# A change to a kernel

A Trainium2 kernel in Tile. Each change is traced through the code before it is run; then its result is given, and at the end why.

## The inputs

From the reference program:

~~~python
D_MODEL = 1024
BATCH = 1
SEQ = 512
DEPTH = 1
CTX_LEN = 256
GRID_W = 64
GLA_HEADS = 4
GLA_DK = 128
GLA_DV = 256
GLA_RANK = 16
GLA_TAU = 16.0
GLA_CHUNK = 64
GLA_QK = GLA_HEADS * GLA_DK
GLA_V = GLA_HEADS * GLA_DV
RET_HEADS = 4
RET_DK = 128
RET_DV = 256
RET_CHUNK = 128
RET_QK = RET_HEADS * RET_DK
RET_V = RET_HEADS * RET_DV
ROPE_BASE = 10000.0
N_GROUPS = 4
EXPERTS_PER_GROUP = 8
N_EXPERTS = N_GROUPS * EXPERTS_PER_GROUP
TOP_K = 2
EXPERT_FF = 256
MOE_BLOCK = 128
NORM_EPS = 1e-6
IN_SPLITS = (GLA_QK, GLA_QK, GLA_V, GLA_V, GLA_RANK, GLA_RANK,
             RET_QK, RET_QK, RET_V, RET_V, D_MODEL, D_MODEL)
IN_WIDTH = sum(IN_SPLITS)
kernel_name = 'hybrid_gla_retention_hmoe_dit_block'
_drawn_inputs = setup_inputs
def setup_inputs(seed: int = 0) -> dict:
    key = jax.random.key(seed)
    ks = jax.random.split(key, 24)
    def nrm(k, shape, scale):
        return jax.random.normal(k, shape, jnp.float32) * scale
    D = D_MODEL
    return {
        'x': nrm(ks[0], (BATCH, SEQ, D), 1.0),
        'c': nrm(ks[1], (BATCH, D), 1.0),
        'ctx': nrm(ks[2], (BATCH, CTX_LEN, D), 1.0),
        'c_ctx': nrm(ks[3], (D,), 1.0),
        'w_ada': nrm(ks[4], (DEPTH, D, 6 * D), D ** -0.5),
        'b_ada': nrm(ks[5], (DEPTH, 6 * D), 0.02),
        'norm_mix': 1.0 + nrm(ks[6], (DEPTH, D), 0.05),
        'norm_ffn': 1.0 + nrm(ks[7], (DEPTH, D), 0.05),
        'w_in': nrm(ks[8], (DEPTH, D, IN_WIDTH), D ** -0.5),
        'gla_lr_w': nrm(ks[9], (DEPTH, 2, GLA_RANK, GLA_QK), GLA_RANK ** -0.5),
        'gla_lr_b': nrm(ks[10], (DEPTH, 2, GLA_QK), 0.1),
        'gla_norm': 1.0 + nrm(ks[11], (DEPTH, GLA_DV), 0.05),
        'w_branch_gla': nrm(ks[12], (DEPTH, GLA_V, D), GLA_V ** -0.5),
        'w_branch_ret': nrm(ks[13], (DEPTH, RET_V, D), RET_V ** -0.5),
        'w_out': nrm(ks[14], (DEPTH, D, D), D ** -0.5),
        'w_router_group': nrm(ks[15], (DEPTH, D, N_GROUPS), D ** -0.5),
        'b_router_group': nrm(ks[16], (DEPTH, N_GROUPS), 0.01),
        'w_router_expert': nrm(ks[17], (DEPTH, D, N_EXPERTS), D ** -0.5),
        'b_router_expert': nrm(ks[18], (DEPTH, N_EXPERTS), 0.01),
        'w_expert_gate': nrm(ks[19], (DEPTH, N_EXPERTS, D, EXPERT_FF), D ** -0.5),
        'w_expert_up': nrm(ks[20], (DEPTH, N_EXPERTS, D, EXPERT_FF), D ** -0.5),
        'w_expert_down': nrm(ks[21], (DEPTH, N_EXPERTS, EXPERT_FF, D), EXPERT_FF ** -0.5),
        'norm_final': 1.0 + nrm(ks[22], (D,), 0.05),
    }
def setup_inputs(seed=0):
    import zlib
    import numpy as np
    out = dict(_drawn_inputs(seed))
    spreads = {}
    factors = {'b_router_group': 5.789, 'b_router_expert': 2.854, 'gla_lr_b': 2.741}
    for name, (base, spread) in spreads.items():
        noise = np.random.default_rng([zlib.crc32(name.encode()), seed]).standard_normal(out[name].shape)
        drawn = base * np.exp(spread * noise) if base else spread * noise
        out[name] = __import__('jax').numpy.asarray(drawn.astype(out[name].dtype))
    for name, factor in factors.items():
        out[name] = (out[name] * factor).astype(out[name].dtype)
    return out
~~~

## The kernel

This version passes the check below. Parts that the changes do not touch are left out, as marked.

~~~python
import math
from contextlib import ExitStack, nullcontext
from functools import partial
import numpy as np
import concourse.bass as bass
import concourse.tile as tile
from concourse import mybir
from concourse._compat import with_exitstack
F32 = mybir.dt.float32
F32R = mybir.dt.float32r
I32 = mybir.dt.int32
U8 = mybir.dt.uint8
U32 = mybir.dt.uint32
AF = mybir.ActivationFunctionType
OP = mybir.AluOpType
PSUM = bass.MemoryType.PSUM
D = 1024
T = 512
TC = 256
NK = 8
H = 4
DK = 128
DV = 256
EPS = 1e-6
# ... lines 25 to 30 stand in the diff
V_C, V_CC, V_NM, V_BA, V_GN, V_LB, V_N, V_N1 = 0, 8, 16, 24, 72, 74, 82, 72
K_ID, K_DM, K_QF, K_QB, K_KD, K_CO, K_SI, K_TR, K_N = 0, 128, 640, 1152, 1664, 1688, 2200, 2712, 2840
# ... lines 33 to 44 stand in the diff
LC = 3
# ... lines 46 to 51 stand in the diff
    k[:, K_ID:K_ID + 128] = np.eye(128)
    hh = np.arange(H, dtype=np.float64)
    lf, lb = np.log1p(-2.0 ** (-5.0 - hh)), np.log1p(-2.0 ** (-5.5 - hh))
    s, t = p[:, None].astype(np.float64), p[None, :].astype(np.float64)
# ... lines 56 to 66 left out
    for i, pos in enumerate((tt // 64, tt % 64)):
# ... lines 68 to 84 left out
def kernel_body(ctx: ExitStack, tc: tile.TileContext, io, dbg=None):
    nc = tc.nc
    dbg = dbg or {}
    sb = ctx.enter_context(tc.tile_pool(name="sb", bufs=1))
    ps = ctx.enter_context(tc.tile_pool(name="ps", bufs=1, space=PSUM))
    dram = ctx.enter_context(tc.tile_pool(name="dram", bufs=1, space=bass.MemoryType.DRAM))
    st_x, st_w = ExitStack(), ExitStack()
    px = st_x.enter_context(tc.tile_pool(name="px", bufs=1, side="right", reuse_waits="tile"))
    pw = st_w.enter_context(tc.tile_pool(name="pw", bufs=1, reuse_waits="tile"))
    def t4(shape, name, dt=F32):
        return sb.tile(shape, dt, name=name, tag="s4", bufs=N4)
    def t2(shape, name, dt=F32):
        return pw.tile(shape, dt, name=name, tag="s2", bufs=N2)
    def t1(shape, name, dt=F32):
        return pw.tile(shape, dt, name=name, tag="s1", bufs=N1)
    def small(n, name, bufs=4):
        return sb.tile([128, n], F32, name=name, bufs=bufs)
    def pj(shape=(128, 512)):
        return ps.tile(list(shape), F32, name="pj", bufs=4)
    def sc(shape=(128, 512)):
        return ps.tile(list(shape), F32, name="sc", bufs=4)
    def rsqrt(var, n, name, eng, half=False, plus=None):
        v, y, a = small(n, name + "v"), small(n, name + "y"), small(n, name + "a")
        if plus is None:
            nc.vector.tensor_scalar(v, var, EPS, None, op0=OP.add)
        else:
            nc.vector.scalar_tensor_tensor(v, var, EPS, plus, op0=OP.add, op1=OP.add)
        nc.vector.tensor_scalar(y.bitcast(I32), v.bitcast(I32), -0.5, float(0x5f3759df), op0=OP.mult, op1=OP.add)
        eng.tensor_scalar(v, v, -0.5, None, op0=OP.mult)
        for _ in range(3):
            if n == 1 and eng is nc.vector:
                eng.scalar_tensor_tensor(a, y, y, v, op0=OP.mult, op1=OP.mult)
            else:
                eng.tensor_mul(a, y, y)
                eng.tensor_mul(a, a, v)
            if eng is nc.vector:
                eng.scalar_tensor_tensor(y, a, 1.5, y, op0=OP.add, op1=OP.mult)
            else:
                eng.tensor_scalar(a, a, 1.5, None, op0=OP.add)
                eng.tensor_mul(y, y, a)
# ... lines 125 to 130 stand in the diff
    vT = sb.tile([128, V_N], F32, name="vT")
    def vectors(parts, a, b):
        vecs = t1([b - a, 128], "vecs")
        for name, at, n, q in parts:
            src = io[name]
            q.dma_start(vecs[at - a:at - a + n], bass.AP(tensor=src.tensor, offset=src.offset, ap=[[128, n], [1, 128]]))
        vp = sc()
        nc.tensor.transpose(vp[:, :b - a], vecs, ident[:b - a, :b - a])
        nc.vector.tensor_copy(vT[:, a:b], vp[:, :b - a])
    xin = [t4([128, D], f"xin{i}") for i in range(6)]
    def load_x(r):
        for i in r:
            src = io["x"][0, 128 * i:128 * (i + 1)] if i < 4 else io["ctx"][0, 128 * (i - 4):128 * (i - 3)]
# ... lines 144 to 177 left out
    last = {}
# ... lines 179 to 193 left out
    nc.vector.tensor_scalar(bsc, vT[:, V_BA + 8:V_BA + 16], 1.0, None, op0=OP.add)
    squares_in(range(2, 6))
    for a, b in ((0, 4), (4, 6)):
        va = small(b - a, f"xva{a}")
        nc.vector.tensor_scalar(va, ss[:, a:b], 1.0 / D, None, op0=OP.mult)
        rs = rsqrt(va, b - a, f"xr{a}", nc.vector)
        for i in range(a, b):
            nc.vector.tensor_scalar(xin[i], xin[i], rs[:, i - a:i - a + 1], None, op0=OP.mult)
    xt = {}
    mus = {}
    def modulation(j):
        pr = sc()
        for k, w in enumerate(ada_t.pop(j)):
            for n in range(2):
                nc.tensor.matmul(pr[:4, :256], scR[:, k].rearrange("p x a -> p (x a)"), w[n],
                                 start=(k == 0 and n == 0), stop=(k == NK - 1 and n == 1), skip_group_check=True)
        row = sb.tile([4, 256], F32, name="adarow", bufs=2)
        with nullcontext() if j else tc.issue_after(last["sq"].ins):
            (nc.vector.tensor_copy if j else nc.scalar.copy)(row, pr[:4, :256])
        pm = pr[:, 256:260].rearrange("p (a b) -> p a b", a=2)
        for a in range(2):
            nc.tensor.matmul(pm[:, a], row[:, 128 * a:128 * a + 128], sel, start=(a == 0), stop=True,
                             skip_group_check=True)
        mu = small(4, "mu", 3).rearrange("p (a b) -> p a b", a=2)
        nc.vector.tensor_scalar(mu[:, 0], pm[:, 0], vT[:, V_BA + j:V_BA + j + 1], None, op0=OP.add)
        nc.vector.tensor_scalar(mu[:, 1], pm[:, 1], bsc[:, j:j + 1], vT[:, V_NM + j:V_NM + j + 1],
                                op0=OP.add, op1=OP.mult)
        mus[j] = mu
    def modulated(j, b):
# ... lines 223 to 229 left out
        pt = sc((128, n * 128))
# ... lines 231 to 237 left out
    items = []
# ... lines 239 to 250 left out
    def mm_feat(accs, w, a, first, ks=range(4)):
# ... lines 252 to 262 left out
    def tok_block(src, col, X, with_ctx, done):
        st = {}
# ... lines 265 to 276 left out
    def feat_block(src, col, X, with_ctx, done):
        st = {}
# ... lines 279 to 292 left out
    gens = []
    B = {}
    def gates(pr):
        held, last = [], None
        for h in (2 * pr, 2 * pr + 1):
            bl, bc, ac = [], t2([128, 2, TC], "bc"), t2([128, 2, TC], "ac")
            for d in range(2):
                pl, pc = sc(), sc((128, TC))
                for w in (w2h, w2l):
                    lw = w[:, d, 128 * h:128 * (h + 1)]
                    nc.tensor.matmul(pl, lw, lrT[:, :T], start=(w is w2h), stop=(w is w2l))
                    nc.tensor.matmul(pc, lw, lrT[:, T:], start=(w is w2h), stop=(w is w2l))
                bias = vT[:, V_LB + 4 * d + h:V_LB + 4 * d + h + 1]
                bl.append(t2([128, T], "bl"))
                for p, n, dst, a in ((pl, T, bl[d], t2([128, T], "al")), (pc, TC, bc[:, d], ac[:, d])):
                    nc.vector.tensor_scalar(dst, p, bias, 0.0, op0=OP.add, op1=OP.min)
                    nc.scalar.activation(a, p, AF.Abs, bias=bias)
                    last = nc.scalar.activation(a, a, AF.Exp, scale=-1.0)
                    held.append((d, n, dst, a))
                yield
            B[h] = bl, bc
        for d, n, dst, a in held:
            with tc.issue_after(last.ins):
                nc.scalar.activation(a, a, AF.Ln, bias=1.0)
            nc.gpsimd.tensor_sub(dst, dst, a)
            if d == 0:
                nc.vector.tensor_tensor_scan(dst, smask[:, :n], dst, 0.0, OP.mult, OP.add)
            else:
                nc.vector.tensor_tensor_scan(dst[:, ::-1], smask[:, :n], dst[:, ::-1], 0.0, OP.mult, OP.add)
            yield
# ... lines 323 to 329 left out
    def gla_head(h):
# ... lines 331 to 337 left out
        for i in range(4):
            nc.scalar.activation(e[:, i], bc.rearrange("p d (c t) -> p (d c) t", t=128)[:, i], AF.Exp,
                                 scale=-1.0 / TAU, bias=tt[:, i:i + 1])
        e2 = e.rearrange("p (d c) t -> p d (c t)", d=2)
        nc.vector.tensor_mul(e2, e2, KC[h][:, None, :].to_broadcast([128, 2, TC]))
        pt = sc((128, 4, 128))
# ... lines 344 to 363 left out
        for d in range(2):
            e = t2([128, 3, 128], "ke")
            for i in range(3):
                c = i + d
                nc.scalar.activation(e[:, i], bl[d][:, 128 * c:128 * (c + 1)], AF.Exp,
                                     scale=-1.0 / TAU, bias=tl[:, 4 * d + c:4 * d + c + 1])
# ... lines 370 to 426 left out
        po = [sc((128, 2, 256)) for _ in range(2)]
# ... lines 428 to 437 left out
        rs = rsqrt(s2, 4, "gr", nc.gpsimd, half=True)
# ... lines 439 to 496 left out
        po = [sc((128, 2, 256)) for _ in range(2)]
# ... lines 498 to 507 left out
        rs = rsqrt(mv[:, :, 1], 4, "rr", nc.gpsimd, half=True)
# ... lines 509 to 580 left out
    ada_b = [t4([128, D], f"adab{g}") for g in range(4)]
    def late_ada():
# ... lines 583 to 610 left out
        nc.sync.dma_start(nfb, bass.AP(tensor=io["norm_ffn"].tensor, offset=io["norm_ffn"].offset, ap=[[0, 128], [1, D]]))
        nc.vector.scalar_tensor_tensor(ada_b[2], ada_b[2], 1.0, nfb, op0=OP.add, op1=OP.mult)
# ... lines 613 to 631 left out
    hres = [None] * 4
# ... lines 633 to 675 left out
            return oT[8 * self.br + k][:, self.part]
    for br, (cm, wb) in enumerate(((C_MG, "w_branch_gla"), (C_MR, "w_branch_ret"))):
        for j in range(4):
            feat_block(w_in, cm + 256 * j, XL, False, keep_m(j))
# ... lines 680 to 686 stand in the diff
    nc.gpsimd.memset(rb[:, 4:8], -3.0e38)
    def iota(shape, name, pattern, base=0, mult=0):
        t = sb.tile(shape, F32, name=name)
        nc.gpsimd.iota(t, pattern=pattern, base=base, channel_multiplier=mult, allow_small_or_imprecise_dtypes=True)
        return t
    iot = iota([128, 128], "iot", [[1, 128]])
    tok1 = iota([128, 4, 1], "tok1", [[128, 4], [0, 1]], mult=1)
    blk = iota([128, 9], "blk", [[128, 9]])
    oh = sb.tile([128, 4, 2, 32], F32, name="oh")
    wk = sb.tile([128, 4, 2], F32, name="wk")
    pre = sb.tile([128, 4, 32], F32, name="pre")
# ... lines 698 to 702 left out
    os_ = sb.tile([128, 4, 32], F32, name="os")
# ... lines 704 to 706 left out
    SS, CN = {}, []
# ... lines 708 to 711 left out
    def squares(i, n, w):
        if n == 0:
            SS[i] = small(2, "hss", 4)
        nc.scalar.activation(w, hres[i][:, 512 * n:512 * (n + 1)], AF.Square, scale=1.0 / 32.0,
                             accum_out=SS[i][:, n:n + 1])
    def route_rows(i):
        r, ss, xf = hres[i], SS.pop(i), t4([128, D], "xf")
        hT = t4([128, NK, 128], "hT")
        pl = sc((128, 40))
        for b in range(2):
            pt = sc((128, 4, 128))
# ... lines 723 to 729 left out
        rs = rsqrt(ss[:, 0:1], 1, "xfr", nc.vector, plus=ss[:, 1:2])
# ... lines 731 to 738 left out
        nc.vector.scalar_tensor_tensor(l, pl, rs, rb, op0=OP.mult, op1=OP.add)
# ... lines 740 to 757 left out
    def gate_weights():
        ge, gw, e2, z = (sb.tile([128, 4] + sh, F32, name=n) for n, sh in (("ge", [4]), ("gw", []), ("e2", []), ("z", [])))
        nc.vector.tensor_sub(ge, lg[:, :, 0:4], mg[:, :, 0:1].to_broadcast([128, 4, 4]))
        nc.scalar.activation(ge, ge, AF.Exp)
        nc.vector.tensor_sub(e2, me[:, :, 1], me[:, :, 0])
        nc.scalar.activation(e2, e2, AF.Exp)
        nc.vector.tensor_reduce(gw, ge, axis=AX, op=OP.add)
        nc.vector.scalar_tensor_tensor(z, e2, 1.0, gw, op0=OP.add, op1=OP.mult)
        nc.vector.reciprocal(wk[:, :, 0], z)
        nc.vector.tensor_mul(wk[:, :, 1], wk[:, :, 0], e2)
# ... lines 768 to 779 left out
    def out_tiles(j, a, w):
# ... lines 781 to 783 left out
        for i in range(4):
# ... lines 785 to 792 left out
            add_rows(i, slice(512, 1024), p, w[:, 0])
# ... lines 794 to 796 left out
    n_wo = len(items)
    for j in range(2):
        out_stream(j)
    for j in range(2, 4):
        for a in range(2):
            items.append((wsrc(io["w_out"][0], 512 * a, 512 * a + 512, 256 * j, 256 * j + 256), partial(out_tiles, j, a)))
# ... lines 803 to 809 stand in the diff
        cn = CN[0]
        nc.vector.tensor_tensor_scan(starts[:, 1:], ones[:, :32], cn[:, 4], 0.0, OP.mult, OP.add)
        a, b = t4([128, 4, 32], "sta"), t4([128, 4, 2, 32], "stb")
        nc.vector.tensor_add(a, cn[:, 0:4], starts[:, None, 0:32].to_broadcast([128, 4, 32]))
        nc.vector.tensor_mul(b, a[:, :, None, :].to_broadcast([128, 4, 2, 32]), oh)
        nc.vector.tensor_reduce(cpos, b, axis=AX, op=OP.add)
        cp = cpos.rearrange("p i k -> p (i k)")
        ge = sb.tile([128, 8, 9], F32, name="cge")
        nc.vector.tensor_tensor(ge, cp[:, :, None].to_broadcast([128, 8, 9]), blk[:, None, :].to_broadcast([128, 8, 9]),
                                OP.is_ge)
        oj = sb.tile([128, 8, 8], F32R, name="oj")
        sm = sb.tile([128, 8], F32, name="sm")
        nc.vector.tensor_reduce(sm, ge[:, :, 1:9], axis=AX, op=OP.add)
        nc.gpsimd.tensor_sub(oj, ge[:, :, 0:8], ge[:, :, 1:9])
        nc.vector.scalar_tensor_tensor(sm, sm, -128.0, cp, op0=OP.mult, op1=OP.add)
        nc.gpsimd.tensor_mul(oj.rearrange("p (i k) j -> p i k j", k=2), oj.rearrange("p (i k) j -> p i k j", k=2),
                             tok1[:, :, :, None].to_broadcast([128, 4, 2, 8]))
        tab = sc((128, 8))
        P = t4([128, 8, 128], "P", F32R)
        for m in range(8):
            nc.vector.tensor_scalar(P[:, m], iot, sm[:, m:m + 1], None, op0=OP.is_equal)
            nc.tensor.matmul(tab, P[:, m], oj[:, m], start=(m == 0), stop=(m == 7))
        last["tok"] = nc.vector.tensor_copy(tokI, tab)
        nc.gpsimd.memset(XS[0][:, :, 1024:], 0.0)
        for j in range(8):
            fetch(j)
        nc.scalar.copy(ctl[:, 0:32], starts[0:1, 0:32])
        nc.scalar.copy(ctl[:, 32:64], cn[0:1, 4])
        nc.scalar.copy(pre, cn[:, 0:4])
        nc.scalar.copy(tot, cn[:, 4])
    XG = []
    def fetch(j):
        XG.append(y4() if j < 4 else xe(1, F32) if j < 6 else t4([128, D], "xg"))
        last["fetch"] = gather(XG[j], tokI[:, j:j + 1], T)
    fl = sb.tile([128, 3, 32], F32, name="fl")
    cum = sb.tile([128, 96], F32, name="cum")
    bno = sb.tile([128, 1], F32, name="bno")
    nc.gpsimd.memset(bno, 0.0)
    pcol = iota([128, 1], "pcol", [[0, 1]], mult=1)
    rowI = sb.tile([128, 8], I32, name="rowI")
    def result_rows():
        t = tot.rearrange("p (a g) -> p g a", g=4)
        y = yst.rearrange("p (a g) -> p g a", g=4)
        w = y4()
        inc, tp = (w[:, a:a + 32].rearrange("p (g a) -> p g a", g=4) for a in (0, 32))
        pos = w[:, 64:192].rearrange("p (i e) -> p i e", i=4)
        row = w[:, 192:448].rearrange("p (i k e) -> p i k e", i=4, k=2)
        nc.vector.tensor_copy(tp, t)
        nc.vector.tensor_tensor_scan(inc.rearrange("p g a -> p (g a)"), ones[:, :32], tp.rearrange("p g a -> p (g a)"),
                                     0.0, OP.mult, OP.add)
# ... lines 860 to 881 stand in the diff
                                OP.is_gt)
        nc.vector.tensor_tensor_scan(cum, ones[:, :96], fl.rearrange("p l e -> p (l e)"), 0.0, OP.mult, OP.add)
        n = sb.tile([1, 1], I32, name="extra")
        nc.vector.tensor_copy(n, cum[0:1, 95:96])
        return nc.values_load(n, min_val=0, max_val=7)
    EX = {}
    def sorted_block(j):
        if j == 0:
            EX[0] = {"x": xk(0)}
        for b in range(2):
            p = sc((128, 4, 128))
            for k in range(4):
                kk = 4 * b + k
                nc.tensor.transpose(p[:, k], XG[j][:, 128 * kk:128 * (kk + 1)], ident)
            o = XS[0][:, 4 * b:4 * b + 4, 128 * j:128 * (j + 1)]
            if j == 0:
                h, l = EX[0]["x"]
                bs = slice(4 * b, 4 * b + 4)
                last[ACT] = nc.scalar.copy(h[:, bs], p)
                last[DVE] = nc.vector.tensor_sub(l[:, bs], p, h[:, bs])
            with after(ACT), after(DVE):
                if b or j == 0:
                    last["xs"] = nc.vector.tensor_copy(o, p)
                else:
                    nc.scalar.copy(o, p)
    IOff = bass.IndirectOffsetOnAxis
    def gather(buf, idx, rows, src=None):
        return nc.gpsimd.indirect_dma_start(out=buf, out_offset=None, in_=xf_d if src is None else src,
                                            in_offset=IOff(ap=idx, axis=0), bounds_check=rows - 1, oob_is_err=False)
    ACT, DVE, STE, SP = (getattr(mybir.EngineType, n) for n in ("Activation", "DVE", "Pool", "SP"))
    STQ = nc.gpsimd
    PM = []
    def after(eng):
        return tc.issue_after(last[eng].ins) if eng in last else nullcontext()
    RING = {}
    def ring(kind, n, size, make):
        r = RING.setdefault(kind, {})
        if n % size not in r:
            r[n % size] = make()
        return r[n % size]
    def m1k(name, n, dt=F32):
        return ring(name, n, 2, lambda: PM[0].tile([128, 256], dt, name=name, tag="m1", bufs=6))
    def y4(dt=F32):
        return PM[0].tile([128, D], dt, name="y", tag="y", bufs=4)
    def xe(e, dt=F32R):
        return PM[0].tile([128, D], dt, name="xe", tag=f"xe{e % 2}", bufs=2)
    def xk(e):
        return tuple(xe(e).rearrange("p (k t) -> p k t", t=128) for _ in range(2))
    def take(e):
        with after(ACT), after(DVE):
            s = nc.values_load(ctl[0:1, e:e + 1], engines=[ACT, DVE], min_val=0, max_val=1024)
        x = XS[0][:, :, bass.ds(s, 128)]
        h, l = xk(e)
        last[ACT] = nc.scalar.copy(h, x)
        last[DVE] = nc.vector.tensor_sub(l, x, h)
        EX[e] = {"x": (h, l)}
    def gate_up(e, a, u, w):
        st = EX[e]
        if a == 0 and u == 0:
            st["gu"] = pj((128, 2, 256))
        for k in range(4):
            kk = 4 * a + k
            for n, (xi, wi) in enumerate(P3):
                nc.tensor.matmul(st["gu"][:, u], st["x"][xi][:, kk], w[wi][:, k],
                                 start=(a == 0 and u == 0 and k == 0 and n == 0), stop=(a == 1 and k == 3 and n == 2),
                                 skip_group_check=True)
        if a == 1 and u == 0 and e + 1 < 32:
            take(e + 1)
        if a == 1 and u == 1:
            hid = m1k("hid", e)
# ... lines 952 to 956 left out
    def hidden(e):
        st = EX[e]
        p = sc((128, 2, 128))
        for k in range(2):
            nc.tensor.transpose(p[:, k], st["hid"][:, 128 * k:128 * (k + 1)], ident)
        hh, hl = (m1k(n, e, F32R).rearrange("p (k t) -> p k t", t=128) for n in ("hh", "hl"))
        nc.scalar.copy(hh, p)
        nc.vector.tensor_sub(hl, p, hh)
        st["h"] = hh, hl
    def down_proj(e, n2, w):
        st = EX[e]
        if n2 == 0:
            st["y"] = y4()
        p = pj()
        for k in range(2):
            for n, (xi, wi) in enumerate(P3):
                nc.tensor.matmul(p, st["h"][xi][:, k], w[wi][:, k], start=(k == 0 and n == 0),
                                 stop=(k == 1 and n == 2))
# ... lines 975 to 989 stand in the diff
        for q in range(0, 128, CH):
            d = stq.dma_start(ys_d[bass.ds(s + q, CH)], EX[e]["y"][q:q + CH], cond=c > q)
            for o in sts + [o for l in STS[-3:] for o in l]:
                tc.declare_no_dep(d.ins, o.ins, reason="rows of other slots")
            sts.append(d)
        last[STE] = sts[-1]
        STS.append(sts)
        del EX[e]
    for e in range(33):
        if e < 32:
            for a in range(2):
                for u, name in enumerate(("w_expert_gate", "w_expert_up")):
                    items.append((wsrc(io[name][0, e], 512 * a, 512 * a + 512, 0, 256), partial(gate_up, e, a, u)))
        if e:
            for n2 in range(2):
                items.append((wsrc(io["w_expert_down"][0, e - 1], 0, 256, 512 * n2, 512 * n2 + 512),
# ... lines 1006 to 1019 stand in the diff
                nc.gpsimd.dma_start(raw, src)
        else:
            last["load"] = nc.sync.dma_start(raw, src)
        raws[n] = raw
    def split_h(n):
        raw = raws[n]
        parts = []
        for a in range(2):
            if n_wo + 4 <= n < n_pre:
                m = n - n_wo - 4
                t = (y4(F32R) if a == 0 else xe(m // 2)).rearrange("p (k c) -> p k c", k=4)
            elif n < n_pre:
                t = t4(list(raw.shape), "wh" if a == 0 else "wl", F32R)
            else:
                t = ring("wh" if a == 0 else "wl", n - n_pre, SM + 1, lambda: t4([128, D], "wh" if a == 0 else "wl", F32R))
                t = t.rearrange("p (k c) -> p k c", k=raw.shape[1])
            parts.append(t)
        nc.scalar.copy(parts[0], raw)
# ... lines 1038 to 1049 stand in the diff
            state[key] += 1
    def pump(steps):
        while steps and gens:
            try:
                next(gens[0])
                steps -= 1
            except StopIteration:
                gens.pop(0)
    items[1:3] = items[2], items[1]
    head = 4
    banks = (pj, pj, pj), (pj, sc)
    upto("loaded", 1, load)
# ... lines 1062 to 1111 left out
    lrs = t4([128, NK, 4, 32], "lrs", F32R)
    for r in range(0, 4, 2):
        nc.scalar.copy(lrs[:, :, r], lrw)
        nc.vector.tensor_sub(lrs[:, :, r + 1], lrw, lrs[:, :, r])
    lrT = px.tile([128, T + TC], F32R, name="lrT")
    w2h, w2l = t4([128, 2, 512], "w2h", F32R), t4([128, 2, 512], "w2l", F32R)
    nc.scalar.copy(w2h, w2)
    nc.gpsimd.tensor_sub(w2l, w2, w2h)
    for X, at, n in ((XL, 0, T), (XC, T, TC)):
        p = pj()
        for k in range(NK):
            for xi in range(2):
                nc.tensor.matmul(p[:, :n], lrs[:, k].rearrange("p r c -> p (r c)"), X[xi][k],
# ... lines 1125 to 1188 stand in the diff
        oe, ol = sb.tile([128, 1], F32, name="oe"), sb.tile([128, 1], F32, name="ol")
        nc.vector.tensor_mul(v, big, iot[:, None, 0:32].to_broadcast([128, 3, 32]))
        nc.vector.tensor_reduce(oe, v.rearrange("p l e -> p (l e)"), axis=AX, op=OP.add)
        nc.vector.tensor_mul(v, big, blk[:, 1:4, None].to_broadcast([128, 3, 32]))
        nc.vector.tensor_reduce(ol, v.rearrange("p l e -> p (l e)"), axis=AX, op=OP.add)
        orw = sb.tile([128, 1], F32, name="orw")
        nc.vector.tensor_mul(v, big, yst[:, None, :].to_broadcast([128, 3, 32]))
        nc.vector.tensor_reduce(orw, v.rearrange("p l e -> p (l e)"), axis=AX, op=OP.add)
        nc.vector.scalar_tensor_tensor(orw, ol, pcol, orw, op0=OP.add, op1=OP.add)
        octl = sb.tile([1, 1], I32, name="octl")
        nc.vector.tensor_copy(octl, oe[0:1])
        e = nc.values_load(octl, min_val=0, max_val=31)
# ... lines 1201 to 1216 left out
        P = t4([128, 8, 128], "P")
# ... lines 1218 to 1226 left out
        xg = t4([128, D], "xg")
# ... lines 1228 to 1244 left out
        hid = t4([128, 256], "hid")
# ... lines 1246 to 1248 left out
        for k in range(2):
            nc.tensor.transpose(p[:, k], hid[:, 128 * k:128 * (k + 1)], ident)
        hT = t4([128, 2, 128], "hoT")
        nc.scalar.copy(hT, p)
        y = t4([128, D], "y")
        for n2 in range(2):
            w = t4([128, 2, 512], "raw")
            nc.sync.dma_start(w, io["w_expert_down"][0, bass.ds(e, 1), :, 512 * n2:512 * (n2 + 1)].rearrange(
                "o (k p) c -> p (o k) c", p=128))
            p = pj()
            for k in range(2):
                nc.tensor.matmul(p, hT[:, k], w[:, k], start=(k == 0), stop=(k == 1))
            cs = slice(512 * n2, 512 * (n2 + 1))
# ... lines 1262 to 1281 stand in the diff
def kernel(**inputs):
    import concourse.bacc as bacc
    from concourse.bass_utils import run_bass_kernel_spmd
    nc = bacc.Bacc("TRN2", target_bir_lowering=False, num_devices=1)
# ... lines 1286 to 1288 left out
    arrays, io = {}, {}
    for n, a in given.items():
        arrays[f"in_{n}"] = a
        io[n] = nc.dram_tensor(f"in_{n}", a.shape, mybir.dt.from_np(a.dtype), kind="ExternalInput").ap()
    io["out"] = nc.dram_tensor("out_0", (1, T, D), F32, kind="ExternalOutput").ap()
# ... lines 1294 to 1297 left out
~~~

## The check

Each version is built for the chip and then run in the instruction-level simulator with its race detector on. The run must end, and the outputs must be finite and agree with the reference within bounds. A version can fail by a data race, a semaphore race, a deadlock, NaN or inf, wrong values, a read of memory that it has not written, or a refusal by the build. The simulator fills memory that was never written with NaN and refuses most reads of bytes that still belong to an earlier tile. Tile gives a tile its slot at its first write; tiles of one tag take their slots in the order in which the code first writes them, while other ready work may be reordered; a deadlock over slots is found when the kernel is built. The race detector takes semaphore waits and drains, with what follows from them, as order. Queue order serves between TensorE's matmuls and transposes, except in the row-tile case below; on another engine it does not order a compute instruction's write after an earlier compute instruction's read, whatever the distance. It also counts as data races, when nothing orders them, two engines on one PSUM bank and 32-partition quadrant, reads included; two matmuls from different row tiles of one tiling mode into one bank and quadrant; and two Pool instructions in which different Q7 cores both read or both write the same 16 partitions, the cores being counted from each operand's start partition. A wait on an engine's compute instruction covers its earlier compute instructions. Most reads of SBUF or PSUM bytes last written under another tensor's name are refused, padding included.

## Change 1, to the kernel above

~~~diff
--- before.py
+++ after.py
@@ -25,6 +25,8 @@
 TAU = 16.0
 RSQ = DK ** -0.5
 NYS = 2 * T + 96
+ZROW = NYS + 128
+EL = 30
 LEVELS = (64, 32, 16, 8, 4, 2, 1)
 C_GQ, C_GK, C_GV, C_GG = 0, 512, 1024, 2048
 C_LR, C_RQ, C_RK, C_RV, C_RG, C_MG, C_MR = 3072, 3104, 3616, 4128, 5152, 6176, 7200
@@ -33,12 +35,9 @@
 N4 = 24
 N2 = 24
 N1 = 9
-NR = 9
-NY = 4
-NS = 3
-NE = 9
+NE = 10
 NR = 5
-SM = 4
+SM = 3
 SB = 3
 CH = 32
 PL = (0, 3)
@@ -46,6 +45,10 @@
 ML = (0, 2)
 NG = 3
 PUMP = 5
+ZI = 40
+LP = 4
+HD = 1
+ZP = (0, 1)
 def constants():
     k = np.zeros((128, K_N), np.float32)
     p = np.arange(128)
@@ -125,6 +128,16 @@
         if half:
             eng.tensor_scalar(y, y, 0.5, None, op0=OP.mult)
         return y
+    def rsqrt1(var, name):
+        v, y, a = small(1, name + "v"), small(1, name + "y"), small(1, name + "a")
+        nc.scalar.activation(y, var, AF.Sqrt, bias=eps)
+        nc.vector.tensor_scalar(v, var, EPS, -0.5, op0=OP.add, op1=OP.mult)
+        nc.vector.reciprocal(y, y)
+        nc.vector.scalar_tensor_tensor(a, y, y, v, op0=OP.mult, op1=OP.mult)
+        nc.vector.scalar_tensor_tensor(y, a, 1.5, y, op0=OP.add, op1=OP.mult)
+        return y
+    eps = sb.tile([128, 1], F32, name="eps")
+    nc.gpsimd.memset(eps, EPS)
     idt = sb.tile([128, 128], F32, name="idt")
     nc.scalar.dma_start(idt, io["k_consts"][:, K_ID:K_ID + 128])
     ident = idt
@@ -680,7 +693,7 @@
         for j in range(4):
             feat_block(io[wb][0], 256 * j, (Branch(br, 0), Branch(br, 1)), False, merge(br, j))
     xf_d = dram.tile([T, D], F32, name="xf_d")
-    ys_d = dram.tile([NYS + 128, D], F32, name="ys_d")
+    ys_d = dram.tile([ZROW + 1, D], F32, name="ys_d")
     wr = sb.tile([128, NK, 40], F32, name="wr")
     rb = sb.tile([128, 40], F32, name="rb")
     nc.gpsimd.memset(wr[:, :, 4:8], 0.0)
@@ -803,7 +816,7 @@
     n_pre = len(items)
     XS = []
     tokI = sb.tile([128, 8], I32, name="tokI")
-    ctl = sb.tile([1, 100], I32, name="ctl")
+    ctl = sb.tile([1, 96], I32, name="ctl")
     yst = sb.tile([128, 32], F32, name="yst")
     gap = iota([128, 4, 8], "gap", [[32, 4], [0, 8]])
     def sort_tokens():
@@ -860,22 +873,15 @@
         nc.vector.tensor_add(inc, inc, gap)
         nc.vector.tensor_sub(y, inc, tp)
         nc.vector.tensor_copy(ctl[:, 64:96], yst[0:1])
-        nc.vector.tensor_copy(ctl[:, 96:100], inc[0:1, :, 7])
         nc.gpsimd.tensor_add(pos, pre, yst[:, None, :].to_broadcast([128, 4, 32]))
+        pl, at = (w[:, a:a + 8].rearrange("p (i e) -> p i e", e=2) for a in (456, 464))
+        nc.vector.tensor_scalar(at, pos[:, :, EL:], float(ZROW), None, op0=OP.subtract)
+        nc.vector.scalar_tensor_tensor(pl, pre[:, :, EL:], 128.0, at, op0=OP.is_lt, op1=OP.mult)
+        nc.vector.tensor_sub(pos[:, :, EL:], pos[:, :, EL:], pl)
         nc.gpsimd.tensor_mul(row, pos[:, :, None, :].to_broadcast([128, 4, 2, 32]), oh)
         rf = w[:, 448:456]
         nc.vector.tensor_reduce(rf, row.rearrange("p i k e -> p (i k) e"), axis=AX, op=OP.add)
         nc.vector.tensor_copy(rowI, rf)
-        z = y4()[0:32]
-        nc.gpsimd.memset(z, 0.0)
-        zs = []
-        for g in range(3):
-            with after(STE):
-                r = nc.values_load(ctl[0:1, 96 + g:97 + g], engines=[STE], min_val=0, max_val=2 * T + 64)
-            last[STE] = STQ.dma_start(ys_d[bass.ds(r, 32)], z)
-            for o in zs:
-                tc.declare_no_dep(last[STE].ins, o.ins, reason="rows of other groups")
-            zs.append(last[STE])
     STS = []
     def overflow():
         nc.vector.tensor_tensor(fl, tot[:, None, :].to_broadcast([128, 3, 32]), blk[:, 1:4, None].to_broadcast([128, 3, 32]),
@@ -975,15 +981,43 @@
         if n2 == 0 and e + 1 < 32:
             hidden(e + 1)
         cs = slice(512 * n2, 512 * (n2 + 1))
-        nc.vector.tensor_mul(st["y"][:, cs], p, ada_b[3][:, cs])
-        if n2 == 1:
-            if e:
-                store(e - 1)
-            if e == 31:
-                store(e)
+        if e < EL:
+            nc.vector.tensor_mul(st["y"][:, cs], p, ada_b[3][:, cs])
+            if n2 == 1:
+                if e:
+                    store(e - 1)
+                if e == EL - 1:
+                    store(e)
+        else:
+            if n2 == 0:
+                YL[e - EL] = xe(e), xe(e)
+            h, l = YL[e - EL]
+            nc.vector.scalar_tensor_tensor(st["y"][:, cs], p, LS["w"][:, e - EL:e - EL + 1], ada_b[3][:, cs],
+                                           op0=OP.mult, op1=OP.mult)
+            nc.scalar.copy(h[:, cs], st["y"][:, cs])
+            nc.vector.tensor_sub(l[:, cs], st["y"][:, cs], h[:, cs])
+    YL, LS = {}, {}
+    def last_rows():
+        w = y4(F32R).rearrange("p (e i t) -> p e i t", e=2, i=4)
+        wt, we = small(16, "wt", 1).rearrange("p (i k e) -> p i k e", k=2, e=2), small(8, "we", 1)
+        nc.vector.tensor_mul(wt, oh[:, :, :, EL:], wk[:, :, :, None].to_broadcast([128, 4, 2, 2]))
+        nc.vector.tensor_add(we.rearrange("p (i e) -> p i e", e=2), wt[:, :, 0], wt[:, :, 1])
+        pw = sc((128, 2))
+        for e in range(2):
+            pt = sc((128, 4, 128))
+            for i in range(4):
+                hot = sb.tile([128, 128], F32, name="hot", bufs=2)
+                nc.vector.tensor_scalar(hot, iot, pre[:, i, EL + e:EL + e + 1],
+                                        os_[:, i, EL + e:EL + e + 1], op0=OP.is_equal, op1=OP.mult)
+                nc.tensor.transpose(pt[:, i], hot, ident)
+                nc.tensor.matmul(pw[:, e:e + 1], hot, we[:, 2 * i + e:2 * i + e + 1],
+                                 start=(e == 0 and i == 0), stop=(e == 1 and i == 3), skip_group_check=True)
+            nc.scalar.copy(w[:, e], pt)
+        LS["w"], LS["T"] = sb.tile([128, 2], F32, name="slotw"), w
+        nc.vector.tensor_copy(LS["w"], pw)
     def store(e):
-        ste, stq = (STE, STQ) if e < 31 else (SP, nc.sync)
-        with after(STE) if e < 31 else tc.issue_after(last["load"].ins):
+        ste, stq = (STE, STQ) if e < EL - 1 else (SP, nc.sync)
+        with after(STE) if e < EL - 1 else tc.issue_after(last["load"].ins):
             s = nc.values_load(ctl[0:1, 64 + e:65 + e], engines=[ste], min_val=0, max_val=NYS)
             c = nc.values_load(ctl[0:1, 32 + e:33 + e], engines=[ste], min_val=0, max_val=512)
         sts = []
@@ -1006,14 +1040,17 @@
                               partial(down_proj, e - 1, n2)))
     raws, staged = {}, {}
     state = {"loaded": 0, "split": 0}
+    order = list(range(NG)) + [NE + NR, NE + NR + 1] + list(range(NG, NE + NR))
+    def raw_tile(m):
+        s = m if m < NE + NR else order[(m - NE - NR) % (NE + NR + 2)]
+        return ring("raw", s, NE + NR + 2, lambda: PM[0].tile([128, D], F32, name="raw", tag="m4", bufs=NR)
+                    if NE <= s < NE + NR else t4([128, D], "raw"))
     def load(n):
         src = items[n][0]
         if n < n_pre:
             raw = t4([128, src.shape[1], src.shape[2]], "raw")
         else:
-            m = n - n_pre
-            raw = ring("raw", m, NE + NR, lambda: t4([128, D], "raw") if m < NE
-                       else PM[0].tile([128, D], F32, name="raw", tag="m4", bufs=NR))
+            raw = raw_tile(n - n_pre)
             raw = raw.rearrange("p (k c) -> p k c", k=src.shape[1])
         if 0 <= n - n_pre - NE - NR < NG:
             with tc.issue_after(last["fetch"].ins):
@@ -1038,12 +1075,12 @@
         staged[n] = tuple(parts)
     def split_l(n):
         h, l = staged[n]
-        eng = nc.gpsimd if n > n_pre + SB and (n - n_pre) % 6 in PL else nc.vector
+        eng = nc.gpsimd if n > n_pre + SB and (n - n_pre) % 6 in PL and n < len(items) - LP else nc.vector
         return eng.tensor_sub(l, raws.pop(n), h)
     def split(n):
         split_h(n)
         split_l(n)
-    py, st_y = [], ExitStack()
+    py, st_y, st_s = [], ExitStack(), ExitStack()
     def upto(key, n, f):
         while state[key] <= min(n, len(items) - 1):
             f(state[key])
@@ -1125,64 +1162,9 @@
                                  start=(k == 0 and xi == 0), stop=(k == NK - 1 and xi == 1))
         nc.vector.tensor_copy(lrT[:, at:at + n], p[:, :n])
         nc.vector.tensor_sub(lrT[64:128, at:at + n], p[64:128, :n], lrT[64:128, at:at + n])
-    ada = late_ada()
-    gens.append(gates(0))
-    n_mr = n_wo - 8
-    for i in range(head - 2, len(items)):
-        if i == len(items) - 8:
-            with tc.issue_after(last[DVE].ins):
-                extra = overflow()
-            nfin = ring("raw", len(items) - n_pre, NE + NR, None)
-            nc.scalar.dma_start(nfin, bass.AP(tensor=io["norm_final"].tensor, offset=io["norm_final"].offset,
-                                              ap=[[0, 128], [1, D]]))
-        if i == n_mr:
-            st_x.close()
-            py.append(st_y.enter_context(tc.tile_pool(name="py", bufs=1, side="right", reuse_waits="tile")))
-        if i == n_wo - 4:
-            for j in range(4):
-                hres[j] = t4([128, D], "hres")
-                nc.scalar.dma_start(hres[j], io["x"][0, 128 * j:128 * (j + 1)])
-        if i == n_wo:
-            st_w.close()
-            PM.append(ctx.enter_context(tc.tile_pool(name="pm", bufs=1, reuse_waits="tile")))
-        if i < n_pre:
-            upto("loaded", min(i + 4 if i < n_wo else i + 5, n_pre - 1), load)
-            upto("split", min(i + 2 if i < n_wo else i + 3, n_pre - 1), split)
-            if i >= n_wo + 2:
-                upto("loaded", n_pre + NE + NR - 1, load)
-        if i == n_pre:
-            st_y.close()
-            XS.append(ctx.enter_context(tc.tile_pool(name="pxs", bufs=1, side="right", reuse_waits="tile")).tile(
-                [128, NK, 1152], F32, name="XS"))
-            with tc.issue_after(last["route"].ins):
-                for n in range(i, i + SB):
-                    split_h(n)
-            sort_tokens()
-            with tc.issue_after(last["tok"].ins):
-                for n in range(i, i + SB):
-                    first = split_l(n)
-                gate_weights()
-            state["split"] = i + SB
-            with tc.issue_after(first.ins):
-                sorted_block(0)
-        if i >= n_pre:
-            upto("split", i + SM, split)
-            upto("loaded", i + NE + NR + SM, load)
-        if i >= head:
-            items[i][1](staged.pop(i))
-            if i == n_pre:
-                for j in range(1, 4):
-                    sorted_block(j)
-            elif i == n_pre + 1:
-                for j in range(4, 8):
-                    sorted_block(j)
-                with tc.issue_after(last["xs"].ins):
-                    result_rows()
-            if i < n_pre:
-                pump(PUMP)
-                if i >= 12:
-                    next(ada, None)
-    with tc.For_i(0, extra, 1) as b:
+    def overflow_block(po):
+        def t4(shape, name, dt=F32):
+            return po.tile(shape, dt, name=name, tag=name, bufs=2 if name == "raw" else 1)
         nc.vector.tensor_scalar(bno, bno, 1.0, None, op0=OP.add)
         big, v = (t4([128, 3, 32], n) for n in ("big", "bigv"))
         nc.vector.scalar_tensor_tensor(big, cum.rearrange("p (l e) -> p l e", l=3), bno, fl, op0=OP.is_equal, op1=OP.mult)
@@ -1262,20 +1244,129 @@
             nc.vector.tensor_mul(y[:, cs], p, ada_b[3][:, cs])
         nc.gpsimd.indirect_dma_start(out=ys_d, out_offset=IOff(ap=orow, axis=0), in_=y, in_offset=None,
                                      bounds_check=NYS - 1, oob_is_err=False)
-    Y = []
-    for i in range(4):
-        Y.append((t4([128, D], "ya"), t4([128, D], "yb")))
-        for k in range(2):
-            gather(Y[i][k], rowI[:, 2 * i + k:2 * i + k + 1], NYS, ys_d[0:NYS])
-    for i, (ya, yb) in enumerate(Y):
-        s1 = small(1, "fs")
-        nc.vector.scalar_tensor_tensor(ya, ya, wk[:, i, 0:1], hres[i], op0=OP.mult, op1=OP.add)
-        nc.vector.scalar_tensor_tensor(ya, yb, wk[:, i, 1:2], ya, op0=OP.mult, op1=OP.add)
-        nc.scalar.activation(yb, ya, AF.Square, scale=1.0 / 32.0, accum_out=s1)
-        rs = rsqrt(s1, 1, "fr", nc.vector)
-        nc.gpsimd.tensor_mul(hres[i], ya, nfin)
-        nc.scalar.activation(ya, hres[i], AF.Copy, scale=rs)
-        nc.sync.dma_start(io["out"][0, 128 * i:128 * (i + 1)], ya)
+    def gather_results(pool):
+        y = []
+        for i in range(4):
+            y.append(tuple(t4([128, D], "yg") if pool is sb else pool.tile([128, D], F32, name=f"y{i}{k}")
+                           for k in range(2)))
+            for k in range(2):
+                g = gather(y[i][k], rowI[:, 2 * i + k:2 * i + k + 1], ZROW + 1, ys_d)
+                if i == k == 0:
+                    for o in [o for l in STS[-4:] for o in l]:
+                        tc.add_manual_dep(g.ins, o.ins.name, mybir.DependencyInfo(
+                            mybir.DependencyClass.Sync, mybir.DependencyReason.DATA), reason="rows of all slots")
+        return y
+    def results(Y):
+        P = {}
+        def combine(i, n, e):
+            cs = slice(512 * n, 512 * (n + 1))
+            if e == 0:
+                P[i, n] = sc() if i < 2 else pj()
+                if i >= HD:
+                    nc.tensor.matmul(P[i, n], ident, hres[i][:, cs], start=True, stop=False)
+            for x in YL[e]:
+                nc.tensor.matmul(P[i, n], LS["T"][:, e, i], x[:, cs], start=(i < HD and e == 0 and x is YL[e][0]),
+                                 stop=(e == 1 and x is YL[e][1]))
+        for i in range(4):
+            for e in range(2):
+                for n in range(2):
+                    combine(i, n, e)
+        for i, (ya, yb) in enumerate(Y):
+            s1 = small(1, "fs")
+            if i < HD:
+                nc.vector.scalar_tensor_tensor(ya, ya, wk[:, i, 0:1], hres[i], op0=OP.mult, op1=OP.add)
+                nc.vector.scalar_tensor_tensor(ya, yb, wk[:, i, 1:2], ya, op0=OP.mult, op1=OP.add)
+            for n in range(2):
+                cs = slice(512 * n, 512 * (n + 1))
+                if i < HD:
+                    nc.vector.tensor_add(ya[:, cs], ya[:, cs], P[i, n])
+                else:
+                    nc.vector.scalar_tensor_tensor(ya[:, cs], ya[:, cs], wk[:, i, 0:1], P[i, n], op0=OP.mult, op1=OP.add)
+            if i >= HD:
+                nc.vector.scalar_tensor_tensor(ya, yb, wk[:, i, 1:2], ya, op0=OP.mult, op1=OP.add)
+            nc.scalar.activation(yb, ya, AF.Square, scale=1.0 / 32.0, accum_out=s1)
+            rs = rsqrt1(s1, "fr")
+            if i in ZP:
+                nc.gpsimd.tensor_mul(yb, ya, nfin)
+                nc.scalar.activation(ya, yb, AF.Copy, scale=rs)
+            else:
+                nc.vector.scalar_tensor_tensor(ya, ya, rs, nfin, op0=OP.mult, op1=OP.mult)
+            nc.sync.dma_start(io["out"][0, 128 * i:128 * (i + 1)], ya)
+    ada = late_ada()
+    gens.append(gates(0))
+    n_mr = n_wo - 8
+    for i in range(head - 2, len(items)):
+        if i == len(items) - 8:
+            with tc.issue_after(last[DVE].ins):
+                extra = overflow()
+            nfin = raw_tile(len(items) - n_pre)
+            nc.scalar.dma_start(nfin, bass.AP(tensor=io["norm_final"].tensor, offset=io["norm_final"].offset,
+                                              ap=[[0, 128], [1, D]]))
+        if i == n_mr:
+            st_x.close()
+            py.append(st_y.enter_context(tc.tile_pool(name="py", bufs=1, side="right", reuse_waits="tile")))
+        if i == ZI:
+            zero = t4([128, D], "zero")
+            nc.gpsimd.memset(zero, 0.0)
+            for r in range(0, ZROW + 1, 128):
+                n = min(128, ZROW + 1 - r)
+                nc.scalar.dma_start(ys_d[r:r + n], zero[:n])
+        if i == n_wo - 4:
+            for j in range(4):
+                hres[j] = t4([128, D], "hres")
+                nc.scalar.dma_start(hres[j], io["x"][0, 128 * j:128 * (j + 1)])
+        if i == n_wo:
+            st_w.close()
+            PM.append(ctx.enter_context(tc.tile_pool(name="pm", bufs=1, reuse_waits="tile")))
+        if i < n_pre:
+            upto("loaded", min(i + 4 if i < n_wo else i + 5, n_pre - 1), load)
+            upto("split", min(i + 2 if i < n_wo else i + 3, n_pre - 1), split)
+            if i >= n_wo + 2:
+                upto("loaded", n_pre + NE + NR - 1, load)
+        if i == n_pre:
+            st_y.close()
+            XS.append(st_s.enter_context(tc.tile_pool(name="pxs", bufs=1, side="right", reuse_waits="tile")).tile(
+                [128, NK, 1152], F32, name="XS"))
+            with tc.issue_after(last["route"].ins):
+                for n in range(i, i + SB):
+                    split_h(n)
+            sort_tokens()
+            with tc.issue_after(last["tok"].ins):
+                for n in range(i, i + SB):
+                    first = split_l(n)
+                gate_weights()
+            state["split"] = i + SB
+            with tc.issue_after(first.ins):
+                sorted_block(0)
+        if i >= n_pre:
+            upto("split", i + SM, split)
+            upto("loaded", n_pre + NE + NR + NG - 1 if i < n_pre + 2 else i + NE + NR + 2 + SM, load)
+        if i == len(items) - 24:
+            last_rows()
+        if i == len(items) - 4:
+            st_s.close()
+            st_f = ExitStack()
+            pf = st_f.enter_context(tc.tile_pool(name="pf", bufs=1, side="right", reuse_waits="tile"))
+            Y = gather_results(pf)
+        if i >= head:
+            items[i][1](staged.pop(i))
+            if i == n_pre:
+                for j in range(1, 4):
+                    sorted_block(j)
+            elif i == n_pre + 1:
+                for j in range(4, 8):
+                    sorted_block(j)
+                with tc.issue_after(last["xs"].ins):
+                    result_rows()
+            if i < n_pre:
+                pump(PUMP)
+                if i >= 12:
+                    next(ada, None)
+    results(Y)
+    st_f.close()
+    with tc.tile_pool(name="po", bufs=1, side="right") as po, tc.For_i(0, extra, 1):
+        overflow_block(po)
+        results(gather_results(sb))
 _INS = ['x', 'c', 'ctx', 'c_ctx', 'w_ada', 'b_ada', 'norm_mix', 'norm_ffn', 'w_in', 'gla_lr_w', 'gla_lr_b',
         'gla_norm', 'w_branch_gla', 'w_branch_ret', 'w_out', 'w_router_group', 'b_router_group',
         'w_router_expert', 'b_router_expert', 'w_expert_gate', 'w_expert_up', 'w_expert_down', 'norm_final']
~~~

### Trace

1. The hunks, in order.
 - Constants: `ZROW = NYS + 128` = 1120 + 128 = 1248, `EL = 30`; `NE` 9 to 10, `SM` 4 to 3, `NR` stays 5, `N4` stays 24; `ZI`, `LP`, `HD`, `ZP` are new.
 - `rsqrt1` and `eps`: small sb tiles and an ACT Sqrt.
 - `ys_d` has 1249 rows; `ctl` has 96 columns.
 - `result_rows`: rows of experts 30 and 31 go to `ZROW`; the zero stores are removed.
 - `down_proj`: the last two experts stay in SBUF (`YL`, tags xe0/xe1). `last_rows`: one tile of tag "y", sc banks, tile "hot".
 - `store` switches queue at `EL - 1`.
 - `raw_tile`: the raw ring grows from 14 to 17 names, in tags s4 and m4.
 - `split_l` uses VectorE for the last `LP` items.
 - Overflow: pool "po". The end: `gather_results`, `results`, pool "pf", zero fill at `ZI`, and the loop moved.

2. `eps` and `rsqrt1`. Is `eps` written before it is read? `nc.gpsimd.memset(eps, EPS)` stands at the top. y = 1/sqrt(var+eps), v = -0.5(var+eps), a = y·y·v, y = (a+1.5)y: one Newton step with the right signs. The Trainium skill gives ACTIVATE a [128,1] pointer bias. This closes.

3. Zero fill. `range(0, 1249, 128)` gives r = 0, 128, ..., 1152; the last n is min(128, 97) = 97, so rows 0..1248 are written. Row `ZROW` = 1248 is covered, and `bounds_check` is `ZROW + 1 - 1` = 1248. The stores later overwrite rows 0..1119 of the same tile, and only store against store has `declare_no_dep`, so the zero DMA stays ordered before a store. No unwritten row can reach the gathers.

4. `result_rows`. `w` columns: pos 64:192, row 192:448, rf 448:456, pl 456:464, at 464:472, all disjoint. For pre = 5, pl = pos - 1248 and pos - pl = 1248. For pre = 130, pl = 0 and pos stays. `ctl` keeps columns 0:96, and the largest index read is 64 + 29. This closes.

5. `last_rows`. `hot` is [token, slot]; its transpose is [slot, token], the lhsT that `combine` needs. `pw` starts only at e = 0, i = 0; column 1 then finds its bits clear and overwrites, as the Trainium skill says in its PSUM page for `first_mm` over a bank. `we[:, 2*i+e]` matches "(i e)". The call at `len(items) - 24` comes before the second half of expert 28's gate_up items, so `LS` is set before down_proj of 30. Its "y" tile is held to the end, leaving three of four for the rotating `st["y"]`, of which e and e-1 are needed. This closes.

6. `YL`. `xe(30)` twice takes both xe0 slots, held earlier by x of expert 30; its gate_up ends before down_proj(30). `xe(31)` likewise follows x of 31, and `take` stops at e + 1 = 31. No cycle there.

7. Raw ring order. `order` = [0,1,2,15,16,3,...,14], 17 names. m = 15, 16, 17 go to s = 0, 1, 2; m = 18 to s = 15; m = 19 to s = 16; m = 20 to s = 3. At i = n_pre + 2 loads go to m = 22 (s = 5) with splits done through m = 5. In steady state load m + 20 reuses the name of m + 3, already split. m = 192 (`nfin`): 177 mod 17 = 7, s = 5, last used by m = 175, split before i = len - 8 (m = 184). Reuse of contents is right.

8. Slots of tag s4. The question is whether 24 slots hold the tiles that live through the expert phase. Each ring returns one tile object for every later use, so a ring tile is released only after its last access near the end. Counted for the passing version:
 - raw: `m < NE` gives 9 in s4 (the other 5 in m4).
 - wh and wl: `SM + 1` = 5 each, 10.
 - `hres`: 4, read at the end.
 - `ada_b[3]`: 1, read by every down_proj.
 Sum: 9 + 10 + 4 + 1 = 24, exactly `N4`.

9. The same count after the change. `raw_tile` takes m4 only where `NE <= s < NE + NR`, that is s = 10..14. s = 0..9 gives 10 in s4, and s = 15, 16 give 2 more: 12. wh and wl: 4 each, 8. `hres` 4, `ada_b[3]` 1. Sum: 12 + 8 + 4 + 1 = 25, one above `N4 = 24`.

10. Can one of the 25 be free when the last is first written? By i = n_pre the ring has raw 0..9. Splits of m = 0..2 and then `upto("split", i + SM, split)` to m = 3 make all four wh and four wl: 10 + 8 + 4 + 1 = 23. At i = n_pre + 2, m = 18 writes s = 15: the 24th. m = 19 writes s = 16: the 25th.
 The transient s4 tiles (`xg`, `P`, `sta`, `stb`) can be gone by then, and that does not help, since 24 slots are held by tiles with later uses. The wh/wl tiles are last used by m = 188..191, the raw tiles by m = 175 and later, `hres` by `results`, `ada_b[3]` by the last down_proj.

11. Can reordering make a release come first? Item 19's split writes wh index 19 % 4 = 3, and m = 23, 27, ..., 191 rewrite that tile after item 19's matmuls have read it. Expert 31's down_proj, the last reader of `ada_b[3]`, also follows item 191. So the last use of any wh tile waits for item 19 or its successors, and raw tile 3 is loaded again for m = 20, 37, ... to the end. The load of m = 19 waits for a release that waits on m = 19: a cycle.
 Lines 583-610 and 633-675 are left out and could rebind `ada_b[3]` or `hres`; the printed allocations are `t4` for both, and both are read at the end.

12. The rest, briefly. `results` holds four sc and four pj banks, each tag with 4 bufs; every group starts with `first_mm` in its own bank (the ident matmul for i >= 1, the first `YL` matmul for i = 0). VectorE reads one PSUM operand per instruction. `hres` is no longer changed, so the loop can repeat `results`. `gather_results(sb)` takes 8 s4 tiles after the rings end. In the tail order the manual edges to `STS[-4:]` are new, and they only add waits.

13. Weighing. Nothing in the values, rows or banks was found wrong. The s4 count is certain on any schedule: 25 tiles that must live together in 24 slots. `SM` freed 2, while `NE` and the two extra ring names took 3. The forecast is a slot deadlock, found when the kernel is built, at the first write of the raw tile for m = 19. The remaining doubt is a rebinding in the lines left out.

Verdict before the run: it deadlocks (chance of passing: 8 in 100).

### Result

The version deadlocked.

~~~text
DeadlockException: Deadlock detected!
Tile hot_11686 (needed by I-11687, InstTensorScalarPtr from kernel.py::1010) is waiting for a slot of tag 'hot' (without tag= or offset=, a tile's tag is its name) of pool 'sb' (bufs=2); all of that tag's slots are held by hot_11678, hot_11682.
Tile raw_8091 (needed by I-8092, InstDMACopy from kernel.py::1059) is waiting for a slot of tag 's4' of pool 'sb' (bufs=24); all of that tag's slots are held by adab3_175, hres_6964, hres_6966, hres_6968, hres_6970, raw_7255, raw_7257, raw_7259, raw_7261, raw_7263, raw_7265, raw_7267, raw_7269, raw_7271, raw_7273, raw_8089, wh_7844, wh_7847, wh_7850, wh_7956, wl_7845, wl_7848, wl_7851, wl_7957.
Tile xe_8574 (needed by I-8576, InstTensorCopy from kernel.py::941) is waiting for a slot of tag 'xe1' of pool 'pm' (bufs=2); all of that tag's slots are held by xe_8314, xe_8315.
If the tiles on a line above must be live at the same time, raise bufs= for their tag or give some of them another tag.
  line 1385, in kernel: with tile.TileContext(nc) as tc:
~~~

## Trying a fix

Steps 8 to 11 found this fault. `raw_8091` is the twelfth raw tile of `s4`; the 24 holders are eleven raw, eight wh and wl, four hres and `adab3_175`. `NE = 10` adds the tile too many. Lowering it needs no extra space.

~~~diff
--- before.py
+++ after.py
@@ -36,5 +36,5 @@
 N2 = 24
 N1 = 9
-NE = 10
+NE = 9
 NR = 5
 SM = 3
~~~

The raw ring has 16 names, eleven in `s4`; with 8 + 4 + 1 that makes 24. The load of m = i + 19 reuses the name of i + 3, already split, and `nfin` takes name 2, last used by m = 176. The `hot` and `xe1` lines look like consequences. The fit leaves no spare slot, and the end phase, never reached before, may hide a second fault. Chance of passing: 77 in 100.

The patched version passed the check.

The run confirms that with `NE = 9` the 24 slots of `s4` suffice, and that the `hot` and `xe1` waits needed no repair of their own; no second fault showed. The patch cures the fault, though a raw load now reuses the tile of 16 items before instead of 17; it was not run on a chip. It gives up one raw tile of load lookahead, 17 ring names becoming 16; the rest of the change stays.

## Why change 1 failed

The rule is in the message: tiles of one tag that must live at the same time may not outnumber its `bufs`. A ring returns the same tile at each reuse, so its slot stays taken until the ring's last use. Before the change no name of the raw ring lay beyond the range of m4, and the sum was exactly `N4`.

On a chip. The build stops while the instructions are being ordered, so no program exists and nothing reaches a chip.

The trace in hindsight. Steps 8 to 11 decided it: their count and the place of the wait, the load for m = 19, hold.

Step 11 is false in calling expert 31's down_proj "the last reader of `ada_b[3]`": `overflow_block` reads it again, so its slot is held longer still. Step 10 has the same error where it ends the use of `ada_b[3]` at "the last down_proj"; neither changes the count. Step 3 is false in "stores later overwrite rows 0..1119": a 32-row chunk with `cond=c > q` may run up to 31 rows past 1119, to 1150, still below `ZROW` = 1248.

Step 5 did not trace the two `hot` slots that the message lists; the passing run shows that two are enough.

The doubt over left-out rebinding in steps 11 and 13 is settled: the `ada_b[3]` tile and the four `hres` are among the holders.

To carry over. When a change resizes rings of long-lived tiles, add up every tile of the tag that must be live at the same time, including names that fall outside the other tag's range, and compare the sum with `bufs`.
